# A change to a kernel

A Trainium2 kernel in raw Bass. Each change is traced through the code before it is run; then its result is given, and at the end why.

## The inputs

From the reference program:

~~~python
D_MODEL = 1024
BATCH = 1
SEQ = 256
DEPTH = 1
HEAD_DIM = 64
N_HEADS_TOTAL = D_MODEL // HEAD_DIM
N_HEADS_MOBA = N_HEADS_TOTAL // 2
N_HEADS_SWA = N_HEADS_TOTAL - N_HEADS_MOBA
N_KV_SWA = 2
GQA_GROUP = N_HEADS_SWA // N_KV_SWA
MIX_WIDTH = N_HEADS_TOTAL * HEAD_DIM
MOBA_BLOCK = 256
MOBA_TOPK = 3
MOBA_QCHUNK = 16
SWA_WINDOW = 128
N_BUCKETS = 32
MAX_DISTANCE = 128
D_FF = 4 * D_MODEL
EPS = 1e-6
W_A = N_HEADS_MOBA * HEAD_DIM
W_QB = N_HEADS_SWA * HEAD_DIM
W_KVB = N_KV_SWA * HEAD_DIM
D_IN = 3 * W_A + W_QB + 2 * W_KVB
MIX_WIDTH_2 = 256
CONV_K = 3
GMLP_GROUPS = 4
GMLP_CHUNK = 128
SB_HEADS = MIX_WIDTH_2 // HEAD_DIM
FOX_HEADS = MIX_WIDTH_2 // HEAD_DIM
Q_BLOCK = 128
N_BRANCH = 4
FFN_HIDDEN = -(-8 * D_MODEL // (3 * 256)) * 256
IN_SPLIT_SIZES = (MIX_WIDTH_2, MIX_WIDTH_2, MIX_WIDTH_2, 2 * MIX_WIDTH_2, MIX_WIDTH_2, MIX_WIDTH_2, MIX_WIDTH_2,
                  MIX_WIDTH_2, MIX_WIDTH_2, MIX_WIDTH_2, FOX_HEADS, N_BRANCH * D_MODEL)
def setup_inputs(seed=0):
    out = dict(first_inputs(seed))
    for name, value in second_inputs(seed + 1).items():
        if name != "x":
            out[name + "_2"] = value
    return out
def setup_inputs(seed=0):
    import zlib
    import numpy as np
    out = dict(_drawn_inputs(seed))
    spreads = {}
    factors = {'sinks': 6.327,
     'b1': 5.465,
     'b2': 8.0,
     'gmlp_ln_g_2': 6.344,
     'gmlp_ln_b_2': 26.21,
     'fox_q_norm_g_2': 8.0,
     'fox_k_norm_g_2': 8.0,
     'b_spatial_2': 3.483,
     'norm_ffn_g_2': 3.115}
    for name, (base, spread) in spreads.items():
        noise = np.random.default_rng([zlib.crc32(name.encode()), seed]).standard_normal(out[name].shape)
        drawn = base * np.exp(spread * noise) if base else spread * noise
        out[name] = __import__('jax').numpy.asarray(drawn.astype(out[name].dtype))
    for name, factor in factors.items():
        out[name] = (out[name] * factor).astype(out[name].dtype)
    return out
~~~

## The kernel

This version passes the check below. Parts that the changes do not touch are left out, as marked.

~~~python
import numpy as np
import concourse.bass as bass
from concourse import mybir
from contextlib import ExitStack
P = 128
ROWS = 256
RT = ROWS // P
D = 1024
KT = D // P
HD = 64
SCALE = HD ** -0.5
EPS = 1e-6
NEG = -1e30
BIG = 3e38
N_HEADS = 16
N_MOBA = 8
# ... lines 17 to 23 left out
D_FF = 4 * D
MIX = 256
FF2 = 2816
N_BRANCH = 4
UNIT = 1024
RING = 4
FIRST_RING = 6
AHEAD = 3
# ... lines 32 to 38 left out
C_GATE = C_F + 4
# ... lines 40 to 47 left out
U_PROJ2 = U_DOWN1 + D_FF // P
U_GB = U_PROJ2 + 22
U_OUT2 = U_GB + N_BRANCH * (KT + 2)
U_UP2 = U_OUT2 + KT
U_DOWN2 = U_UP2 + 2 * FF2 // P
U_END = U_DOWN2 + FF2 // P
ADA_FIRST = 2 * KT
# ... lines 55 to 57 left out
def ada_units_after(u):
    first = ADA_FIRST + sum(ada_after(v) for v in range(u))
# ... lines 60 to 69 left out
BIAS_AFTER = [5, 19]
# ... lines 71 to 83 left out
ROWS_OUT1, ROWS_DOWN1, ROWS_GATE0, ROWS_OUT2, ROWS_DOWN2 = 0, 1, 2, 10, 11
# ... lines 85 to 87 left out
N_IN1, N_Y1, N_FF1, N_Y2, N_MIX, N_FF2 = range(6)
RSTD_ORDER = [(N_IN1, 0), (N_IN1, 1), (N_Y1, 0), (N_FF1, 0), (N_Y1, 1), (N_FF1, 1),
              (N_Y2, 0), (N_MIX, 0), (N_Y2, 1), (N_MIX, 1), (N_FF2, 0), (N_FF2, 1)]
SQUARE_ORDER = [(n, r) for n in (N_IN1, N_FF1, N_MIX, N_FF2) for r in range(RT)]
X_PROJ1, X_UP1, X_PROJ2, X_OUT2, X_UP2 = range(5)
# ... lines 93 to 110 left out
def build_program(nc, a):
# ... lines 112 to 129 left out
    out_dram = a["out"][0].rearrange("(r p) n -> p r n", p=P)
    bias_dram = nc.dram_tensor("bias_by_distance", [N_HEADS, COPIES, DIST], f32, kind="Internal").ap()
    ctx = ExitStack()
    with ctx:
        def sb(name, shape, dt=f32, scope=ctx):
            return scope.enter_context(nc.sbuf_tensor(name, shape, dt))
        def sem(name):
            return ctx.enter_context(nc.semaphore(name))
        raw_align = sb("raw_align", [P, 480])
        raw = sb("raw", [P, RING, UNIT])
        wh = sb("wh", [P, RING, UNIT], f32r)
        wl = sb("wl", [P, RING, UNIT], f32r)
        xT = sb("xT", [P, KT, 2 * ROWS], f32r)
        x_eps = sb("x_rows", [P, RT, D + 16])[:, :, 0:D + 1]
        x = x_eps[:, :, 0:D]
        xr = sb("rows_tmp", [P, RT, D])
# ... lines 146 to 156 left out
        G1 = sb("G1", [P, D])
        G2 = sb("G2", [P, D])
        b2row = sb("b2row", [1, D])
        ident = sb("ident", [P, P])
        ones = sb("ones", [P, P])
# ... lines 162 to 165 left out
        mhalf = sb("mhalf", [P, 16])
# ... lines 167 to 180 left out
        ss = sb("ss", [P, 6, RT, 2])
        ms = sb("ms", [P, 6, RT])
        rstd = sb("rstd", [P, 6, RT])
# ... lines 184 to 202 left out
        with ExitStack() as s1:
            hid = sb("hid", [P, D_FF // P, 2 * ROWS], f32r, s1)
# ... lines 205 to 228 left out
        acc = [ctx.enter_context(nc.psum_tensor(f"acc{i}", [P, 512], f32)) for i in range(4)]
        aux = [ctx.enter_context(nc.psum_tensor(f"aux{i}", [P, 512], f32)) for i in range(4)]
        first_full = [sem(f"first_full{i}") for i in range(FIRST_RING)]
        raw_full = [sem(f"raw_full{i}") for i in range(RING)]
        rounded, split_ready, unit_done, rows_ready = sem("rounded"), sem("split_ready"), sem("unit_done"), sem("rows_ready")
# ... lines 234 to 246 left out
        ss_ready, rstd_ready, normed, resid = sem("ss_ready"), sem("rstd_ready"), sem("normed"), sem("resid")
# ... lines 248 to 263 left out
        ln_stat, ln_rstd_ready, vn_ready, gmix_done, yb_ready, yb_psum = (sem(n) for n in ("ln_stat", "ln_rstd_ready", "vn_ready", "gmix_done", "yb_ready", "yb_psum"))
        y_ready = sem("y_ready")
        xc_ready, conv_ready = sem("xc_ready"), sem("conv_ready")
        fx_stat, fx_rstd_ready, fx_normed, fx_psum, fxT_ready = (sem(n) for n in ("fx_stat", "fx_rstd_ready", "fx_normed", "fx_psum", "fxT_ready"))
        z_psum, z_abs, z_exp, z_ln, sp_made, sp_masked = (sem(n) for n in ("z_psum", "z_abs", "z_exp", "z_ln", "sp_made", "sp_masked"))
# ... lines 269 to 274 stand in the diff
        def raw_slot(r):
            return raw[:, r, :] if r < RING else raw_more[:, r - RING, :]
        def col_src(w, col):
            return w[:, :, col:col + P]
        def proj1_col(k):
# ... lines 280 to 290 left out
        def _(sp):
# ... lines 292 to 297 left out
            def slot_free(place):
                if place >= FIRST_RING:
                    kind, i = STREAM[place - FIRST_RING]
                    sp.wait_ge(ada_used if kind == "ada" else split_ready, i + 1)
            def free(u):
                sp.wait_ge(split_ready, u - RING + 1)
            for place, (kind, k) in enumerate(STREAM):
                slot_free(place)
                slot, done = raw_slot(place % FIRST_RING), first_full[place % FIRST_RING]
# ... lines 307 to 321 left out
                if kind == "w" and k in BIAS_AFTER:
                    sp.wait_ge(dist_stored, 16)
                    half = BIAS_AFTER.index(k)
# ... lines 325 to 357 left out
            for k, (form, col, g) in enumerate(PROJ2):
                free(U_PROJ2 + k)
                if form == "narrow":
                    sp.dma_start(slot2(U_PROJ2 + k), w_in2[:, 2 * g:2 * g + 2, col:col + 512]).then_inc(full(U_PROJ2 + k), 16)
                else:
                    sp.dma_start(slot8(U_PROJ2 + k), col_src(w_in2, col)).then_inc(full(U_PROJ2 + k), 16)
            for n in range(N_BRANCH):
                u0 = U_GB + n * (KT + 2)
                for k in range(KT + 2):
                    free(u0 + k)
                    if k < KT:
                        src = w_in2_rows[P * k:P * (k + 1), C_GATE + D * n:C_GATE + D * (n + 1)]
                    else:
                        src = w_branch[n, P * (k - KT):P * (k - KT + 1), :]
                    sp.dma_start(raw[:, slot_of(u0 + k), :], src).then_inc(full(u0 + k), 16)
                if n == 0:
                    sp.wait_ge(normed, 3 * RT)
                    sp.dma_start(G1[:, :], a["norm_ffn_g_2"][0].partition_broadcast(P)).then_inc(gain_loaded, 16)
            for k in range(KT):
                free(U_OUT2 + k)
                sp.dma_start(raw[:, slot_of(U_OUT2 + k), :], w_out2[P * k:P * (k + 1), :]).then_inc(full(U_OUT2 + k), 16)
            with sp.Fori(0, FF2 // P // 2) as i:
                for k in range(RING):
                    free(U_UP2 + RING * i + k)
                    sp.dma_start(slot8(U_UP2 + k), w_up2[:, :, bass.ds(2 * P * i + FF2 * (k % 2) + P * (k // 2), P)])\
                        .then_inc(full(U_UP2 + k), 16)
# ... lines 384 to 394 stand in the diff
            def link(ins):
                steps[0] += 1
                ins.then_inc(pool_step, 1)
                pool.wait_ge(pool_step, steps[0])
            def rsqrt(out, tmp, in_, scale, n, done):
                link(nc.gpsimd.tensor_scalar(tmp, in_, scale, EPS, ALU.mult, ALU.add))
                nc.gpsimd.tensor_tensor(out, tmp, mhalf[:, 0:n], ALU.pow).then_inc(done, 1)
            nc.gpsimd.memset(ada_sum[:, D * C_SC1:D * (C_SC1 + 1)], 0.0).then_inc(ada_zeroed, 1)
            link(nc.gpsimd.memset(ident[:, :], 0.0))
            nc.gpsimd.affine_select(out=ident[:, :], in_=ident[:, :], compare_op=ALU.not_equal, fill=1.0, base=0,
                                    pattern=[[-1, P]], channel_multiplier=1).then_inc(consts_made, 1)
            nc.gpsimd.memset(x_eps[:, :, D:D + 1], (EPS * D) ** 0.5)
# ... lines 407 to 428 left out
            def norm_rstd(n, r):
                mean = ss[:, n, r, 0:1]
                if n in (N_Y1, N_Y2):
                    mean = ms[:, n, r:r + 1]
                    squared = 4 * (N_Y1, N_Y2).index(n) + 2 * r
                    pool.wait_ge(bank_squared, squared + 1)
                    link(nc.gpsimd.tensor_scalar(mean, ss[:, n, r, 0:1], 1.0, EPS, ALU.mult, ALU.add))
                    pool.wait_ge(bank_squared, squared + 2)
                    link(nc.gpsimd.tensor_tensor(mean, mean, ss[:, n, r, 1:2], ALU.add))
                else:
                    pool.wait_ge(ss_ready, SQUARE_ORDER.index((n, r)) + 1)
                nc.gpsimd.tensor_tensor(rstd[:, n, r:r + 1], mean, mhalf[:, 0:1], ALU.pow).then_inc(rstd_ready, 1)
# ... lines 441 to 447 left out
            nc.gpsimd.tensor_tensor(G2[:, :], G2[:, :], xr[:, 1, :], ALU.mult).then_inc(gain_scaled, 1)
# ... lines 449 to 466 left out
            for p in range(2):
                for b in range(2):
                    pool.wait_ge(sp_made, 2 * p + b + 1)
                    diag = probs[:, b, 0:384].rearrange("p (b q) -> p b q", b=3)[:, 0:3:2, :]
                    nc.gpsimd.affine_select(out=diag, in_=diag, compare_op=ALU.is_gt, fill=0.0, base=0,
                                            pattern=[[0, 2], [1, P]], channel_multiplier=-1).then_inc(sp_masked, 1)
                for b in range(2):
                    pool.wait_ge(w_exped, 2 * p + b + 1)
# ... lines 475 to 482 stand in the diff
            def round_unit(full, raw_unit, wait_full, wait_free, s):
                act.wait_ge(full, wait_full)
                if wait_free is not None:
                    act.wait_ge(unit_done, wait_free)
                A(wh[:, s, :], raw_unit, ACT.Copy).then_inc(rounded, 1)
            def round_static(u):
                if u < U_END:
                    r, count = raw_place(u)
                    full = (first_full if u < U_UP1 else raw_full)[r]
                    round_unit(full, raw_slot(r), 16 * count, u - RING + 1 if u >= RING else None, slot_of(u))
            def round_looped(u0, i, k):
                s, count = raw_place(u0 + k)
                round_unit(raw_full[s], raw_slot(s), 16 * count + 16 * i, u0 + k - RING + 1 + RING * i, s)
            junk = [t[:, 0:D + 1] for t in (act_all, val_all)]
            def square_rows(n, r):
                A(junk[r if n == N_IN1 else 1], x_eps[:, r, :], ACT.Square, scale=D ** -0.5, accum_out=ss[:, n, r, 0:1]).then_inc(ss_ready, 1)
            def square_banks(n, r, rows, u_last):
                for c in range(2):
                    g = 2 * r + c
                    if g < 3:
                        act.wait_ge(rows_ready, 3 * rows + g + 1)
                    else:
                        act.wait_ge(unit_done, u_last + 1)
                    A(junk[0][:, 512 * c:512 * (c + 1)], acc[g][:, :], ACT.Square, scale=D ** -0.5, accum_out=ss[:, n, r, c:c + 1])\
                        .then_inc(bank_squared, 1)
            def from_transposed(t, r, kts, scale, bias=None):
                for kt in kts:
# ... lines 510 to 515 left out
                    src = aux[2 * r + kt // 4][:, P * (kt % 4):P * (kt % 4 + 1)]
# ... lines 517 to 529 left out
            def from_transposed_both(t, scale, bias, units):
                for kt in range(KT):
# ... lines 532 to 535 left out
                    A(tmpT[:, kt % 4, :], aux[kt // 2][:, ROWS * (kt % 2):ROWS * (kt % 2) + ROWS], ACT.Identity,
                      scale=scale[:, kt:kt + 1], bias=bias[:, kt:kt + 1]).then_inc(tmpT_done, 2)
# ... lines 538 to 574 left out
            for kt in range(KT):
                act.wait_ge(mod_psum, kt // 4 + 1)
                A(junk[0][:, P * kt:P * (kt + 1)], acc[kt // 4][:, P * (kt % 4):P * (kt % 4 + 1)], ACT.Identity,
                  accum_out=modT[:, M_SH1 + kt:M_SH1 + kt + 1]).then_inc(shift_summed, 1)
# ... lines 579 to 601 left out
            def exp_head(h):
                for r in range(RT):
                    act.wait_ge(scored, 2 * h + r + 1)
                    lo, n = (0, 128) if r == 0 else (129, 256)
# ... lines 606 to 610 left out
                    A(probs[:, b, lo:lo + n], logits[:, b, lo:lo + n], ACT.Exp, bias=nmax[:, h, r:r + 1], scale=-1.0,
                      accum_out=lsum[:, h, r:r + 1]).then_inc(exped, 1)
# ... lines 613 to 617 left out
            def copy_probsT(h):
# ... lines 619 to 622 left out
                src = aux[2] if h < N_HEADS else aux[1 + b]
# ... lines 624 to 661 left out
            with act.Fori(0, D_FF // P // RING) as i:
                for k in range(RING):
                    round_looped(U_UP1 + AHEAD, i, k)
                    act.wait_ge(unit_done, U_UP1 + k + 1 + RING * i)
                    act.wait_ge(hid_ready, RING * i + k + 1)
                    A(act_t[:, k, :], acc[k][:, 0:ROWS], ACT.Relu, bias=vT[:, bass.ds(V_B1 + k + RING * i, 1)]).then_inc(acc_free, 1)
                    act.wait_ge(acc_free, F_PROJ1 + k + 1 + RING * i)
                    A(hid[:, RING * i + k, 0:ROWS], act_t[:, k, :], ACT.Square).then_inc(hid_hi, 1)
                    if k == 1:
                        act.wait_ge(g2_used, i + 1)
                        act.dma_start(xr[:, 0, :], w_ada_rows[bass.ds(P * i, P), D * C_G2:]).then_inc(g2_full, 16)
            with act.Fori(0, D_FF // P // RING - 1) as i:
                for k in range(RING):
                    round_looped(U_DOWN1 + AHEAD, i, k)
            round_static(U_PROJ2 - 1)
            gain_rows(1)
            act.wait_ge(ws_psum, 1)
            A(wspT[:, :, :], aux[2][:, :].rearrange("p (g t) -> p g t", g=4), ACT.Copy).then_inc(ws_copied, 1)
            act.wait_ge(late_loaded, 16 * 6)
            A(wfh[:, :, :], wf[:, :, :], ACT.Copy).then_inc(wf_split, 1)
            square_banks(N_Y2, 0, ROWS_DOWN1, U_PROJ2 - 1)
            round_static(U_PROJ2)
            act.wait_ge(resid, 3)
            square_rows(N_MIX, 0)
            round_static(U_PROJ2 + 1)
# ... lines 687 to 695 stand in the diff
                    round_static(U_PROJ2 + k + AHEAD)
                act.wait_ge(unit_done, U_PROJ2 + k + 1)
                if k == 3:
                    for r in range(RT):
                        A(gu[:, r, :], acc[r][:, :], ACT.Gelu_apprx_tanh).then_inc(acc_free, 1)
                elif 4 <= k < 6:
                    A(sbT[:, k - 4, :], acc[k - 2][:, 0:ROWS], ACT.Copy, scale=SCALE).then_inc(acc_free, 1)
                elif 6 <= k < 8:
                    A(sbT[:, k - 4, :], acc[k - 6][:, 0:ROWS], ACT.Copy).then_inc(acc_free, 1)
                elif k == 11:
                    for r in range(RT):
                        A(svq[:, r, :], acc[2 + r][:, :], ACT.Copy).then_inc(acc_free, 1)
                elif k == 15:
                    for r in range(RT):
                        A(fkv[:, r, :], acc[r][:, :], ACT.Copy).then_inc(acc_free, 1)
                elif 16 <= k < 20:
                    A(cbc[:, k - 16, :], acc[(2, 3, 0, 1)[k - 16]][:, 0:ROWS], ACT.Copy).then_inc(acc_free, 1)
            def softplus_exps(p):
# ... lines 714 to 718 left out
                for b in range(2):
                    act.wait_ge(z_abs, 2 * p + b + 1)
                    A(logits[:, b, 0:384], logits[:, b, 0:384], ACT.Exp, scale=-1.0).then_inc(z_exp, 1)
# ... lines 722 to 725 left out
            for n in range(N_BRANCH):
                for k in range(KT + 2):
# ... lines 728 to 742 left out
                    for step, p in steps_at(ACT_STEPS, i):
# ... lines 744 to 764 left out
                        elif step == "FTQ" or step == "FTK":
# ... lines 766 to 768 left out
                            A(fT[:, 2 * s:2 * s + 2, :], aux[3 - s][:, :].rearrange("p (t n) -> p t n", t=2), ACT.Identity,
                              scale=gain).then_inc(fxT_ready, 1)
# ... lines 771 to 786 left out
                                copy_probsT(N_HEADS + 2 * p + b)
            from_transposed_plain(X_OUT2, 0)
            round_static(U_OUT2 + AHEAD)
            from_transposed_plain(X_OUT2, 1)
            for k in range(RING, KT):
# ... lines 792 to 803 stand in the diff
                    act.wait_ge(unit_done, U_UP2 + k + 1 + RING * i)
                    act.wait_ge(hid_ready, RING + D_FF // P + 2 * i + k // 2 - 1)
                    A(act_t[:, k, :], acc[k][:, ROWS:], ACT.Copy).then_inc(part_copied, 1)
                    if k % 2 == 1:
                        act.wait_ge(acc_free, F_PROJ2 + RING * i + k)
                        A(act_t[:, k - 1, :], val_t[:, k - 1, :], ACT.Silu).then_inc(silu_done, 1)
            for k in range(FF2 // P):
                round_static(U_DOWN2 + k + AHEAD)
        @block.vector
        def _(dve):
            V = nc.vector
            steps = [0]
            def link(ins):
                steps[0] += 1
                ins.then_inc(dve_step, 1)
                dve.wait_ge(dve_step, steps[0])
            def low_unit(wait, r, s):
                dve.wait_ge(rounded, wait)
                V.tensor_tensor(wl[:, s, :], raw_slot(r), wh[:, s, :].bitcast(f32), ALU.subtract).then_inc(split_ready, 1)
# ... lines 823 to 825 left out
            def split(dst, src, done):
                link(V.tensor_copy(dst[:, 0:ROWS], src))
                V.tensor_tensor(dst[:, ROWS:], src, dst[:, 0:ROWS].bitcast(f32), ALU.subtract).then_inc(done, 1)
            def normalise(n, r):
                dve.wait_ge(rstd_ready, RSTD_ORDER.index((n, r)) + 1)
                V.tensor_scalar(xr[:, r, :], x[:, r, :], rstd[:, n, r:r + 1], None, ALU.mult).then_inc(normed, 1)
            def scaled_rows(r, count):
                dve.wait_ge(gain_loaded, 16 * count)
                dve.wait_ge(dve_step, steps[0])
                dve.wait_ge(resid, 2 * RT + r + 1)
                link(V.tensor_tensor(xr[:, r, :], x[:, r, :], G1[:, :], ALU.mult))
            def normalise_scaled(n, r):
                dve.wait_ge(rstd_ready, RSTD_ORDER.index((n, r)) + 1)
                V.tensor_scalar(xr[:, r, :], xr[:, r, :], rstd[:, n, r:r + 1], None, ALU.mult).then_inc(normed, 1)
            def normalise_by_rows(n, r, count):
                dve.wait_ge(gain_loaded, 16 * count)
                dve.wait_ge(rstd_ready, RSTD_ORDER.index((n, r)) + 1)
                V.scalar_tensor_tensor(out=xr[:, r, :], in0=x[:, r, :], scalar=rstd[:, n, r:r + 1], in1=G1[:, :],
                                       op0=ALU.mult, op1=ALU.mult).then_inc(normed, 1)
            def low_columns(t, r, half):
                dve.wait_ge(tmpT_done, X_COUNT * t + KT * r + 4 * half + 4)
                hi, lo = (xT[:, 4 * half:4 * half + 4, o + P * r:o + P * (r + 1)] for o in (0, ROWS))
                V.tensor_tensor(lo, aux[2 * r + half][:, :].rearrange("p (t n) -> p t n", t=4), hi.bitcast(f32), ALU.subtract)\
                    .then_inc(xT_ready, 4)
            def split_columns(t, r, kts, n):
                for kt in kts[::n]:
                    dve.wait_ge(tmpT_done, X_COUNT * t + KT * r + kt + n)
                    src = tmpT[:, kt % 4:kt % 4 + n, P * r:P * (r + 1)]
                    hi, lo = (xT[:, kt:kt + n, o + P * r:o + P * (r + 1)] for o in (0, ROWS))
                    link(V.tensor_copy(hi, src))
                    V.tensor_tensor(lo, src, hi.bitcast(f32), ALU.subtract).then_inc(xT_ready, n)
            def split_both(t, units):
                for kt in range(0, KT, 2):
                    dve.wait_ge(tmpT_done, X_COUNT * t + 2 * kt + 4)
                    src, dst = tmpT[:, kt % 4:kt % 4 + 2, :], xT[:, kt:kt + 2, :]
                    link(V.tensor_copy(dst[:, :, 0:ROWS], src))
                    V.tensor_tensor(dst[:, :, ROWS:], src, dst[:, :, 0:ROWS].bitcast(f32), ALU.subtract).then_inc(xT_ready, 4)
                    if kt + 1 in units:
                        low_static(units[kt + 1])
            def gated(n, r, c, gain):
                dve.wait_ge(bank_squared, 4 * (N_Y1, N_Y2).index(n) + 2 * r + c + 1)
                cols = slice(512 * c, 512 * (c + 1))
                ins = V.tensor_tensor(xr[:, r, cols], acc[2 * r + c][:, :], gain[:, cols], ALU.mult)
                if c == 1:
                    link(ins)
            def gated_residual(n, r):
                dve.wait_ge(rstd_ready, RSTD_ORDER.index((n, r)) + 1)
                V.scalar_tensor_tensor(out=x[:, r, :], in0=xr[:, r, :], scalar=rstd[:, n, r:r + 1], in1=x[:, r, :],
                                       op0=ALU.mult, op1=ALU.add).then_inc(resid, 1)
            def plain_residual(r, rows, u_last, half_done=None):
                for c in range(2):
                    g = 2 * r + c
                    if g < 3:
                        dve.wait_ge(rows_ready, 3 * rows + g + 1)
                    else:
                        dve.wait_ge(unit_done, u_last + 1)
                    xs = x[:, r, 512 * c:512 * (c + 1)]
                    ins = V.tensor_tensor(xs, acc[g][:, :], xs, ALU.add)
                    if half_done is not None:
                        ins.then_inc(half_done, 1)
                    elif c == 1:
                        ins.then_inc(resid, 1)
# ... lines 888 to 893 stand in the diff
            V.tensor_copy(vT[:, 0:V_EARLY], aux[0][:, 0:V_EARLY]).then_inc(vec_ready, 1)
            dve.wait_ge(c_ready, 1)
            dve.wait_ge(ada_bias, 16)
            def ada(i):
                chunk, kt = divmod(i, KT)
# ... lines 899 to 902 left out
                sums = ada_sum[:, D * chunk:D * (chunk + 1)]
                V.scalar_tensor_tensor(out=sums, in0=raw_slot(place % FIRST_RING), scalar=cT[:, kt:kt + 1], in1=sums,
                                       op0=ALU.mult, op1=ALU.add).then_inc(ada_used, 1)
            for i in range(ADA_FIRST):
                ada(i)
            def sum_columns(dst, banks, count, halves=(0, 1)):
                for half in halves:
                    dve.wait_ge(mod_psum, count + half + 1)
# ... lines 911 to 914 left out
            V.scalar_tensor_tensor(out=A1[:, :], in0=modT[:, M_SC1:M_SC1 + KT], scalar=1.0, in1=vT[:, V_N0:V_N0 + KT],
                                   op0=ALU.add, op1=ALU.mult).then_inc(mod_ready, 1)
# ... lines 917 to 919 left out
            V.tensor_scalar(nsink[:, :], sinks[:, :], -1.0, None, ALU.mult).then_inc(nsink_made, 1)
# ... lines 921 to 925 left out
            def score_head(h, bias):
                b = h % 2
                bank = aux[b] if h < N_HEADS else (aux[0], aux[3])[b]
                first = nsink[:, h - N_MOBA:h - N_MOBA + 1] if N_MOBA <= h < N_HEADS else big[:, 0:1]
# ... lines 930 to 998 left out
            with dve.Fori(0, D_FF // P // RING) as i:
                for k in range(RING):
                    low_unit(U_UP1 + AHEAD + k + 1 + RING * i, slot_of(U_UP1 + AHEAD + k), slot_of(U_UP1 + AHEAD + k))
                    dve.wait_ge(acc_free, F_PROJ1 + k + 1 + RING * i)
                    V.tensor_tensor(val_t[:, k, :], act_t[:, k, :], act_t[:, k, :], ALU.mult).then_inc(hid_sq, 1)
# ... lines 1004 to 1009 left out
                V.scalar_tensor_tensor(out=G2[:, :], in0=xr[:, 0, :], scalar=cT[:, bass.ds(i, 1)], in1=G2[:, :],
                                       op0=ALU.mult, op1=ALU.add).then_inc(g2_used, 1)
            with dve.Fori(0, D_FF // P // RING - 1) as i:
                for k in range(RING):
                    low_unit(U_DOWN1 + AHEAD + k + 1 + RING * i, slot_of(U_DOWN1 + AHEAD + k), slot_of(U_DOWN1 + AHEAD + k))
            dve.wait_ge(wf_split, 1)
            V.tensor_tensor(wfl[:, :, :], wf[:, :, :], wfh[:, :, :].bitcast(f32), ALU.subtract).then_inc(wf_split, 1)
            V.tensor_scalar(gqs[:, :], vT[:, V_GQ:V_GQ + 1], SCALE, None, ALU.mult)
            dve.wait_ge(g_ready, 4)
            low_static(U_PROJ2 - 1)
            gated(N_Y2, 0, 0, G2)
            gated(N_Y2, 0, 1, G2)
            gated_residual(N_Y2, 0)
            low_static(U_PROJ2)
# ... lines 1024 to 1036 stand in the diff
            for k in range(22):
                if k >= 1:
                    low_static(U_PROJ2 + k + AHEAD)
                if k == 5:
                    for r in range(RT):
                        dve.wait_ge(acc_free, F_UP1 + r + 1)
                        link(V.bn_stats(bnst[:, r, :], gu[:, r, MIX:]))
                        V.bn_aggr(bnag[:, r, :], bnst[:, r, :]).then_inc(ln_stat, 1)
                if k == 7:
                    for r in range(RT):
                        dve.wait_ge(ln_rstd_ready, r + 1)
                        link(V.tensor_scalar(vn[:, r, :], gu[:, r, MIX:], bnag[:, r, 0:1], ln_rstd[:, r:r + 1],
                                             ALU.subtract, ALU.mult))
                        link(V.tensor_tensor(vn[:, r, :], vn[:, r, :], lng[:, :], ALU.mult))
                        V.tensor_tensor(vn[:, r, :], vn[:, r, :], lnb[:, :], ALU.add).then_inc(vn_ready, 1)
# ... lines 1052 to 1082 left out
            for n in range(N_BRANCH):
                for k in range(KT + 2):
# ... lines 1085 to 1087 left out
                    else:
                        for r in range(RT):
                            for g in (2 * r, 2 * r + 1):
# ... lines 1091 to 1094 left out
                                half = slice(512 * (g % 2), 512 * (g % 2) + 512)
# ... lines 1096 to 1104 left out
                    for step, p in steps_at(DVE_STEPS, i):
                        if step == "GMIX":
                            dve.wait_ge(gmix_done, 1)
                            for g in range(4):
                                cols = slice(HD * g, HD * (g + 1))
                                ins = V.scalar_tensor_tensor(out=yb[:, :, cols],
# ... lines 1111 to 1133 left out
                        elif step == "ARG":
                            for b in range(2):
                                dve.wait_ge(arg_psum, 2 * p + b + 1)
                                dve.wait_ge(z_copied, 2 * p + b + 1)
                                V.tensor_tensor(logits[:, b, 0:384], aux[1 + b][:, 0:384], z_sb[b], ALU.add).then_inc(arg_made, 1)
# ... lines 1139 to 1151 left out
            low_static(U_OUT2 + AHEAD - 1)
            merge(N_BRANCH - 1, 1)
            low_static(U_OUT2 + AHEAD)
            split_columns(X_OUT2, 0, range(4, KT), 4)
            split_columns(X_OUT2, 1, range(KT), 4)
            for k in range(RING, KT):
                low_static(U_OUT2 + k)
            plain_residual(0, ROWS_OUT2, U_UP2 - 1)
# ... lines 1160 to 1169 stand in the diff
            low_static(U_UP2 + 1)
            low_static(U_UP2 + 2)
            with dve.Fori(0, FF2 // P // 2) as i:
                for k in range(RING):
                    low_unit(U_UP2 + AHEAD + k + 1 + RING * i, slot_of(U_UP2 + AHEAD + k), slot_of(U_UP2 + AHEAD + k))
                    dve.wait_ge(part_copied, RING * i + k + 1)
                    V.tensor_tensor(val_t[:, k, :], acc[k][:, 0:ROWS], act_t[:, k, :], ALU.add).then_inc(acc_free, 1)
                    if k % 2 == 1:
# ... lines 1178 to 1180 left out
                        V.tensor_tensor(val_t[:, k, :], val_t[:, k, :], act_t[:, k - 1, :], ALU.mult).then_inc(gate_up_done, 1)
                        dve.wait_ge(gate_up_done, t + 1)
                        V.tensor_copy(hid[:, t, 0:ROWS], val_t[:, k, :]).then_inc(hid_sq, 1)
                        dve.wait_ge(hid_sq, D_FF // P + t + 1)
                        V.tensor_tensor(hid[:, t, ROWS:], val_t[:, k, :], hid[:, t, 0:ROWS].bitcast(f32),
# ... lines 1186 to 1193 stand in the diff
            def transpose(out, in_, n=P):
                return mm(out, in_, ident[0:n, 0:n], start=True, stop=True, is_transpose=True)
            def col_unit(u, wait, bank, moving, waits=None):
                s = slot_of(u)
                pe.wait_ge(split_ready, wait)
                for kt in range(KT):
                    if waits is not None:
                        pe.wait_ge(xT_ready, waits(kt))
                    w = slice(P * kt, P * (kt + 1))
                    hi, lo = moving[:, kt, 0:ROWS], moving[:, kt, ROWS:]
                    mm(bank[:, 0:ROWS], wh[:, s, w], hi, start=(kt == 0), stop=False)
                    mm(bank[:, 0:ROWS], wh[:, s, w], lo, start=False, stop=False)
                    ins = mm(bank[:, 0:ROWS], wl[:, s, w], hi, start=False, stop=(kt == KT - 1))
                ins.then_inc(unit_done, 1)
            def both_unit(u, wait, bank, moving, waits=None):
                s = slot_of(u)
                pe.wait_ge(split_ready, wait)
                for kt in range(KT):
                    if waits is not None:
                        pe.wait_ge(xT_ready, waits(kt))
                    w = slice(P * kt, P * (kt + 1))
                    mm(bank[:, :], wh[:, s, w], moving[:, kt, :], start=(kt == 0), stop=False, skip_group_check=True)
                    ins = mm(bank[:, 0:ROWS], wl[:, s, w], moving[:, kt, 0:ROWS], start=False, stop=(kt == KT - 1),
                             skip_group_check=True)
# ... lines 1218 to 1226 stand in the diff
                for j in range(2):
                    ins = three(bank[:, :], still[:, 2 * g + j, :], r, s, slice(512 * j, 512 * (j + 1)),
                                g == 0 and j == 0, g == 3 and j == 1)
                return ins
            def narrow_unit(u, g, banks, still):
                narrow_half(u, g, banks[0], still, 0)
                narrow_half(u, g, banks[1], still, 1).then_inc(unit_done, 1)
            def wide_half(u, still, r, first, last, bank_wait=None):
                s = slot_of(u)
                pe.wait_ge(split_ready, u + 1)
                for g in (2 * r, 2 * r + 1):
                    if bank_wait is not None:
                        pe.wait_ge(bank_wait[0], bank_wait[1] + g + 1)
                    ins = three(acc[g][:, :], still, r, s, slice(512 * (g % 2), 512 * (g % 2) + 512), first, last)
                    if last and g < 3:
                        ins.then_inc(rows_ready, 1)
                return ins
            def wide_unit(u, still, first, last, bank_wait=None):
                wide_half(u, still, 0, first, last, bank_wait)
                wide_half(u, still, 1, first, last, bank_wait).then_inc(unit_done, 1)
            def wide_rows(u0, still, ks, r, first, last):
                for k in ks:
# ... lines 1249 to 1257 stand in the diff
            def to_columns_both(src, t, wait):
                for r in range(RT):
                    pe.wait_ge(wait, r + 1)
                    for kt in range(KT):
                        ins = transpose(aux[kt // 2][:, ROWS * (kt % 2) + P * r:ROWS * (kt % 2) + P * (r + 1)],
                                        src[:, r, P * kt:P * (kt + 1)])
# ... lines 1264 to 1267 left out
            def transpose_sums(chunk, banks):
                for t in range(KT):
                    lo = D * chunk + P * t
# ... lines 1271 to 1273 left out
            def sums_to_rows(sums):
                for half in range(2):
                    mm(aux[half][:, :], ones[:, :], sums[:, 512 * half:512 * (half + 1)], start=True, stop=True).then_inc(g_psum, 1)
            def spin(bank, n):
                for _ in range(n):
                    mm(bank[:, 0:ROWS], ident[:, :], upper[:, 0:ROWS], start=True, stop=True)
# ... lines 1280 to 1283 left out
            mm(aux[1][0:N_HEADS, 0:DIST], relw[:, :], onehot[:, :], start=True, stop=True).then_inc(dist_done, 1)
# ... lines 1285 to 1407 left out
            pe.wait_ge(resid, RT)
            spin(acc[0], 2)
            with pe.Fori(0, D_FF // P // RING) as i:
                for k in range(RING):
                    pe.wait_ge(acc_free, F_PROJ1 - RING + k + 1 + RING * i)
                    col_unit(U_UP1 + k, U_UP1 + k + 1 + RING * i, acc[k], xT, columns_ready(X_UP1) if k == 0 else None)
            n_hid = D_FF // P
            for k in range(n_hid - RING):
                pe.wait_ge(hid_ready, RING + k + 1)
                wide_unit(U_DOWN1 + k, hid[:, k, :], k == 0, False, (acc_free, F_UP1 - RING) if k == 0 else None)
                if k == n_hid // 2:
# ... lines 1419 to 1425 stand in the diff
                ins = transpose(aux[2][:, P * g:P * (g + 1)], wsp[:, g, :])
            ins.then_inc(ws_psum, 1)
            pe.wait_ge(hid_ready, RING + n_hid)
            for r in range(RT):
                wide_rows(U_DOWN1, lambda k: hid[:, k, :], range(n_hid - RING, n_hid), r, None, n_hid - 1)
            pe.wait_ge(g_ready, 4)
# ... lines 1432 to 1438 stand in the diff
                    pe.wait_ge(xT_ready, X_COUNT * X_PROJ2 + KT * r + 2 * k + 2)
                    ins = narrow_half(U_PROJ2 + k, k, acc[r], xT, r)
                    if r == 0 and k == 2:
                        to_columns(xr, 1, X_PROJ2, normed, 2 * RT + 2)
                    if r == 1:
                        ins.then_inc(unit_done, 1)
            pe.wait_ge(resid, 2 * RT)
            for k in range(4, 22):
                u = U_PROJ2 + k
# ... lines 1448 to 1462 left out
                if k == 17:
                    pe.wait_ge(wf_split, 2)
                    pe.wait_ge(tmpT_done, X_COUNT * (X_PROJ2 + 1))
                    o = aux[1][0:4, 0:ROWS]
                    for kt in range(KT):
                        hi, lo = xT[:, kt, 0:ROWS], xT[:, kt, ROWS:]
# ... lines 1469 to 1472 left out
            for n in range(N_BRANCH):
                for k in range(KT + 2):
# ... lines 1475 to 1484 left out
                    else:
                        if k == KT:
                            done, count = ((conv_ready, 2), (y_ready, 2), (sb_ready, 2), (fox_ready, 2))[n]
                            pe.wait_ge(done, count)
                        wide_unit(u, yT[:, 2 * n + k - KT, :], k == KT, k == KT + 1, (sig_done, 4 * n) if k == KT else None)
                    for step, p in steps_at(PE_STEPS, i):
# ... lines 1491 to 1512 left out
                        elif step == "FTQ" or step == "FTK":
# ... lines 1514 to 1517 left out
                            for t in range(2):
                                for r in range(RT):
                                    src = (svq[:, r, 256 + P * t:256 + P * (t + 1)], fkv[:, r, P * t:P * (t + 1)])[s]
# ... lines 1521 to 1564 left out
            spin(aux[3], 2)
            to_columns(merged, 0, X_OUT2, merged_ready, 4 * (N_BRANCH - 1) - RT)
            spin(aux[3], 3)
            for r in range(RT):
                for k in range(RING):
                    if k % 4 == 0:
                        pe.wait_ge(xT_ready, X_COUNT * X_OUT2 + KT * r + 4)
                    ins = wide_half(U_OUT2 + k, xT[:, k, :], r, k == 0, False)
                    if r == 0 and k == 0:
                        to_columns(merged, 1, X_OUT2, merged_ready, 4 * (N_BRANCH - 1))
                    if r == 1:
# ... lines 1576 to 1588 stand in the diff
                    both_unit(U_UP2 + k, U_UP2 + k + 1 + RING * i, acc[k], xT, columns_ready(X_UP2) if k == 0 else None)
            n_hid = FF2 // P
            for k in range(n_hid - RING):
# ... lines 1592 to 1599 stand in the diff
    exact = N_BUCKETS // 2
    large = exact + (np.log(np.maximum(n, 1).astype(np.float32) / exact) / np.float32(np.log(MAX_DISTANCE / exact))
                     * (N_BUCKETS - exact)).astype(np.int32)
    bucket = np.where(n < exact, n, np.minimum(large, N_BUCKETS - 1))
    t = np.zeros((WMASK_ROW + 1, DIST), np.float32)
# ... lines 1605 to 1628 left out
~~~

## The check

Each version is built for the chip and then run in the instruction-level simulator with its race detector on. The run must end, and the outputs must be finite and agree with the reference within bounds. A version can fail by a data race, a semaphore race, a deadlock, NaN or inf, wrong values, a read of memory that it has not written, or a refusal by the build. The simulator fills memory that was never written with NaN and refuses most reads of bytes that still belong to an earlier tile. The race detector takes semaphore waits and drains, with what follows from them, as order. Queue order serves between TensorE's matmuls and transposes, except in the row-tile case below; on another engine it does not order a compute instruction's write after an earlier compute instruction's read, whatever the distance. It also counts as data races, when nothing orders them, two engines on one PSUM bank and 32-partition quadrant, reads included; two matmuls from different row tiles of one tiling mode into one bank and quadrant; and two Pool instructions in which different Q7 cores both read or both write the same 16 partitions, the cores being counted from each operand's start partition. A wait on an engine's compute instruction covers its earlier compute instructions. Most reads of SBUF or PSUM bytes last written under another tensor's name are refused, padding included.

## Change 1, to the kernel above

~~~diff
--- before.py
+++ after.py
@@ -269,6 +269,7 @@
         arg_psum, w_exped, w_masked, pvs_done, sb_ready, fox_ready = (sem(n) for n in ("arg_psum", "w_exped", "w_masked", "pvs_done", "sb_ready", "fox_ready"))
         dve_step, pool_step = sem("dve_step"), sem("pool_step")
         out_ready, out_done = sem("out_ready"), sem("out_done")
+        quarter_ready, resid_part, rows_scaled = sem("quarter_ready"), sem("resid_part"), sem("rows_scaled")
         block = ctx.enter_context(nc.Block())
         def slot_of(u):
             return u % RING
@@ -384,11 +385,11 @@
             for k in range(FF2 // P):
                 free(U_DOWN2 + k)
                 sp.dma_start(raw[:, slot_of(U_DOWN2 + k), :], w_down2[P * k:P * (k + 1), :]).then_inc(full(U_DOWN2 + k), 16)
-            for g in range(2 * RT):
-                sp.wait_ge(out_ready, g + 1)
-                cols = slice(512 * (g % 2), 512 * (g % 2) + 512)
-                sp.dma_start(out_dram[:, g // 2, cols], x[:, g // 2, cols]).then_inc(out_done, 16)
-            sp.wait_ge(out_done, 16 * 2 * RT)
+            pieces = [(0, 0, 512), (0, 512, D), (1, 0, 512), (1, 512, 768), (1, 768, D)]
+            for i, (r, lo, hi) in enumerate(pieces):
+                sp.wait_ge(out_ready, i + 1)
+                sp.dma_start(out_dram[:, r, lo:hi], x[:, r, lo:hi]).then_inc(out_done, 16)
+            sp.wait_ge(out_done, 16 * len(pieces))
         @block.gpsimd
         def _(pool):
             steps = [0]
@@ -475,8 +476,10 @@
                     diag = probsT[:, b, :].rearrange("p (b q) -> p b q", b=3)[:, 0:3:2, :]
                     nc.gpsimd.affine_select(out=diag, in_=diag, compare_op=ALU.is_gt, fill=0.0, base=0,
                                             pattern=[[0, 2], [1, P]], channel_multiplier=-1).then_inc(w_masked, 1)
-            for r in range(RT):
-                norm_rstd(N_FF2, r)
+            norm_rstd(N_FF2, 0)
+            pool.wait_ge(ss_ready, len(SQUARE_ORDER) + 1)
+            link(nc.gpsimd.tensor_tensor(ms[:, N_FF2, 1:2], ss[:, N_FF2, 1, 0:1], ss[:, N_FF2, 1, 1:2], ALU.add))
+            nc.gpsimd.tensor_tensor(rstd[:, N_FF2, 1:2], ms[:, N_FF2, 1:2], mhalf[:, 0:1], ALU.pow).then_inc(rstd_ready, 1)
         @block.scalar
         def _(act):
             A = nc.scalar.activation
@@ -687,9 +690,9 @@
             square_banks(N_Y2, 1, ROWS_DOWN1, U_PROJ2 - 1)
             round_static(U_PROJ2 + 2)
             high_columns(X_PROJ2, 0)
+            round_static(U_PROJ2 + 3)
             act.wait_ge(resid, 4)
             square_rows(N_MIX, 1)
-            round_static(U_PROJ2 + 3)
             high_columns(X_PROJ2, 1)
             for k in range(22):
                 if k >= 1:
@@ -792,12 +795,20 @@
                 round_static(U_OUT2 + k)
             act.wait_ge(resid, 5)
             square_rows(N_FF2, 0)
-            for k in range(AHEAD):
+            for k in range(AHEAD - 1):
                 round_static(U_UP2 + k)
             high_columns(X_UP2, 0)
-            act.wait_ge(resid, 6)
-            square_rows(N_FF2, 1)
+            for i, (done, count, lo, hi) in enumerate([(resid_part, 2, 0, 768), (resid, 6, 768, D + 1)]):
+                act.wait_ge(done, count)
+                A(junk[1][:, lo:hi], x_eps[:, 1, lo:hi], ACT.Square, scale=D ** -0.5, accum_out=ss[:, N_FF2, 1, i:i + 1])\
+                    .then_inc(ss_ready, 1)
+            act.wait_ge(rows_scaled, 1)
+            act.wait_ge(rstd_ready, RSTD_ORDER.index((N_FF2, 1)) + 1)
+            for half in range(2):
+                cols = slice(512 * half, 512 * (half + 1))
+                A(xr[:, 1, cols], xr[:, 1, cols], ACT.Copy, scale=rstd[:, N_FF2, 1:2]).then_inc(normed, 1)
             high_columns(X_UP2, 1)
+            round_static(U_UP2 + AHEAD - 1)
             with act.Fori(0, FF2 // P // 2) as i:
                 for k in range(RING):
                     round_looped(U_UP2 + AHEAD, i, k)
@@ -888,6 +899,13 @@
                     else:
                         steps[0] += 1
                         ins.then_inc(dve_step, 1)
+            def residual_in_parts(rows, u_last, quarters, part_done, all_done):
+                parts = [(2, 0, 512, rows_ready, 3 * rows + 3), (3, 512, 768, quarter_ready, quarters), (3, 768, D, unit_done, u_last + 1)]
+                for g, lo, hi, ready, count in parts:
+                    dve.wait_ge(ready, count)
+                    xs = x[:, 1, lo:hi]
+                    V.tensor_tensor(xs, acc[g][:, lo % 512:lo % 512 + hi - lo], xs, ALU.add)\
+                        .then_inc(all_done if hi == D else part_done, 1)
             V.memset(ada_sum[:, D * C_SH1:D * (C_SH1 + 1)], 0.0).then_inc(ada_zeroed, 1)
             V.memset(val_t[:, :, :], 0.0).then_inc(hid_ready, RING)
             dve.wait_ge(vec_cols, 1)
@@ -1024,13 +1042,13 @@
             normalise_by_rows(N_MIX, 0, 2)
             low_static(U_PROJ2 + 1)
             gated(N_Y2, 1, 0, G2)
+            low_columns(X_PROJ2, 0, 0)
             gated(N_Y2, 1, 1, G2)
-            low_columns(X_PROJ2, 0, 0)
             gated_residual(N_Y2, 1)
             low_columns(X_PROJ2, 0, 1)
             low_static(U_PROJ2 + 2)
+            normalise_by_rows(N_MIX, 1, 2)
             low_static(U_PROJ2 + 3)
-            normalise_by_rows(N_MIX, 1, 2)
             low_columns(X_PROJ2, 1, 0)
             low_columns(X_PROJ2, 1, 1)
             V.memset(xcp[:, :, 0:2], 0.0)
@@ -1160,10 +1178,10 @@
             scaled_rows(0, 3)
             normalise_scaled(N_FF2, 0)
             low_static(U_UP2)
-            plain_residual(1, ROWS_OUT2, U_UP2 - 1)
-            scaled_rows(1, 3)
+            residual_in_parts(ROWS_OUT2, U_UP2 - 1, 1, resid_part, resid)
+            dve.wait_ge(resid, 2 * RT + 2)
+            V.tensor_tensor(xr[:, 1, :], x[:, 1, :], G1[:, :], ALU.mult).then_inc(rows_scaled, 1)
             low_columns(X_UP2, 0, 0)
-            normalise_scaled(N_FF2, 1)
             low_columns(X_UP2, 0, 1)
             low_columns(X_UP2, 1, 0)
             low_columns(X_UP2, 1, 1)
@@ -1186,8 +1204,8 @@
                                         ALU.subtract).then_inc(hid_ready, 1)
             for k in range(FF2 // P):
                 low_static(U_DOWN2 + k + AHEAD)
-            for r in range(RT):
-                plain_residual(r, ROWS_DOWN2, U_END - 1, out_ready)
+            plain_residual(0, ROWS_DOWN2, U_END - 1, out_ready)
+            residual_in_parts(ROWS_DOWN2, U_END - 1, 2, out_ready, out_ready)
         @block.tensor
         def _(pe):
             mm = nc.tensor.matmul
@@ -1218,9 +1236,9 @@
                 ins.then_inc(unit_done, 1)
             def three(bank, still, r, s, cols, first, last):
                 hi, lo = still[:, P * r:P * (r + 1)], still[:, ROWS + P * r:ROWS + P * (r + 1)]
-                mm(bank, hi, wh[:, s, cols], start=first, stop=False)
-                mm(bank, hi, wl[:, s, cols], start=False, stop=False)
-                return mm(bank, lo, wh[:, s, cols], start=False, stop=last)
+                mm(bank, hi, wh[:, s, cols], start=first, stop=False, skip_group_check=True)
+                mm(bank, hi, wl[:, s, cols], start=False, stop=False, skip_group_check=True)
+                return mm(bank, lo, wh[:, s, cols], start=False, stop=last, skip_group_check=True)
             def narrow_half(u, g, bank, still, r):
                 s = slot_of(u)
                 pe.wait_ge(split_ready, u + 1)
@@ -1249,9 +1267,24 @@
                     ins = wide_half(u0 + k, still(k), r, k == first, k == last)
                     if r == RT - 1:
                         ins.then_inc(unit_done, 1)
-            def to_columns(src, r, t, wait, count):
-                pe.wait_ge(wait, count)
+            def last_rows_bank2(u0, still, ks):
+                for k in ks:
+                    pe.wait_ge(split_ready, u0 + k + 1)
+                    ins = three(acc[2][:, :], still(k), 1, slot_of(u0 + k), slice(0, 512), False, k == ks[-1])
+                ins.then_inc(rows_ready, 1)
+            def last_rows_bank3(u0, still, ks):
+                for q in range(2):
+                    for k in ks:
+                        ins = three(acc[3][:, 256 * q:256 * (q + 1)], still(k), 1, slot_of(u0 + k),
+                                    slice(512 + 256 * q, 768 + 256 * q), False, k == ks[-1])
+                        if q == 1:
+                            ins.then_inc(unit_done, 1)
+                        elif k == ks[-1]:
+                            ins.then_inc(quarter_ready, 1)
+            def to_columns(src, r, t, wait, count, half_count=None):
                 for kt in range(KT):
+                    if kt % 4 == 0:
+                        pe.wait_ge(wait, count if kt or half_count is None else half_count)
                     ins = transpose(aux[2 * r + kt // 4][:, P * (kt % 4):P * (kt % 4 + 1)], src[:, r, P * kt:P * (kt + 1)])
                     if kt % 4 == 3:
                         ins.then_inc(nt_ready, 1)
@@ -1419,7 +1452,8 @@
                     pe.wait_ge(late_loaded, 16 * 6)
                 if n_hid // 2 <= k < n_hid // 2 + 4:
                     g = k - n_hid // 2
-                    mm(acc[g][:, :], ones[0:1, 0:P], b2row[0:1, 512 * (g % 2):512 * (g % 2) + 512], start=False, stop=False)
+                    mm(acc[g][:, :], ones[0:1, 0:P], b2row[0:1, 512 * (g % 2):512 * (g % 2) + 512], start=False, stop=False,
+                       skip_group_check=True)
             pe.wait_ge(gain_scaled, 2)
             sums_to_rows(G2)
             for g in range(4):
@@ -1432,7 +1466,7 @@
             pe.wait_ge(ws_copied, 1)
             spin(aux[3], 2)
             to_columns(xr, 0, X_PROJ2, normed, 2 * RT + 1)
-            spin(aux[3], 4)
+            spin(aux[3], 2)
             pe.wait_ge(resid, RT + 1)
             for r in range(RT):
                 for k in range(4):
@@ -1576,13 +1610,14 @@
                         ins.then_inc(unit_done, 1)
             pe.wait_ge(xT_ready, X_COUNT * (X_OUT2 + 1))
             wide_rows(U_OUT2, lambda k: xT[:, k, :], range(RING, KT), 0, None, KT - 1)
-            wide_rows(U_OUT2, lambda k: xT[:, k, :], range(RING, KT - 1), 1, None, KT - 1)
+            wide_rows(U_OUT2, lambda k: xT[:, k, :], range(RING, KT - 2), 1, None, KT - 1)
+            last_rows_bank2(U_OUT2, lambda k: xT[:, k, :], (KT - 2, KT - 1))
             to_columns(xr, 0, X_UP2, normed, 3 * RT + 1)
-            wide_rows(U_OUT2, lambda k: xT[:, k, :], range(KT - 1, KT), 1, None, KT - 1)
-            spin(aux[3], 8)
-            to_columns(xr, 1, X_UP2, normed, 3 * RT + 2)
+            last_rows_bank3(U_OUT2, lambda k: xT[:, k, :], (KT - 2, KT - 1))
+            spin(aux[3], 5)
+            to_columns(xr, 1, X_UP2, normed, 3 * RT + 3, 3 * RT + 2)
             pe.wait_ge(resid, 3 * RT)
-            spin(acc[0], 2)
+            spin(acc[0], 1)
             with pe.Fori(0, FF2 // P // 2) as i:
                 for k in range(RING):
                     pe.wait_ge(acc_free, F_PROJ2 - RING + k + 1 + RING * i)
@@ -1592,8 +1627,9 @@
                 pe.wait_ge(hid_ready, RING + D_FF // P + k + 1)
                 wide_unit(U_DOWN2 + k, hid[:, k, :], k == 0, False, (acc_free, F_PROJ2 + 2 * n_hid - 4) if k == 0 else None)
             pe.wait_ge(hid_ready, RING + D_FF // P + n_hid)
-            for r in range(RT):
-                wide_rows(U_DOWN2, lambda k: hid[:, k, :], range(n_hid - RING, n_hid), r, None, n_hid - 1)
+            wide_rows(U_DOWN2, lambda k: hid[:, k, :], range(n_hid - RING, n_hid), 0, None, n_hid - 1)
+            last_rows_bank2(U_DOWN2, lambda k: hid[:, k, :], range(n_hid - RING, n_hid))
+            last_rows_bank3(U_DOWN2, lambda k: hid[:, k, :], range(n_hid - RING, n_hid))
 def bucket_table():
     dist = 255 - np.arange(DIST)
     n = np.maximum(dist, 0)
~~~

### Trace

1. The hunks in order:
 - New semaphores `quarter_ready`, `resid_part`, `rows_scaled`.
 - SP: the output goes out in five pieces instead of four.
 - Pool: the N_FF2 row 1 statistic becomes a sum of two parts in `ms`.
 - ACT, PROJ2: `round_static(U_PROJ2 + 3)` moves up.
 - ACT, UP2: row 1 squares are split at 768, ACT normalises `xr[:, 1]` in place, and the last rounding moves down.
 - DVE: new `residual_in_parts`.
 - DVE, PROJ2: two reorderings.
 - DVE, UP2: row 1 is scaled without normalising.
 - DVE, end: row 1 output is taken in parts.
 - PE: group-check flags in `three` and the b2row matmul; `last_rows_bank2`, `last_rows_bank3`; a two-step wait in `to_columns`; fewer spins; new tails for OUT2 and DOWN2.

2. Output pieces. `plain_residual(0, ..., out_ready)` gives counts 1 and 2, and `residual_in_parts` gives 3, 4, 5 for columns 0:512, 512:768, 768:1024. SP waits i+1 for i=0..4 on the same ranges, then 80 on `out_done`. All `out_ready` increments come from DVE. The counts match.

3. Pool statistic. Does the count of `ss_ready` fit? SQUARE_ORDER has 8 entries. The two ACT parts raise it to 8 and 9, and Pool waits for `len + 1` = 9. The parts read 0:768 and 768:1025 with `accum_out` in `ss[..., 0:1]` and `[..., 1:2]`, so the epsilon column is in the second part. Pool adds them, `link` waits for completion, and `pow` raises `rstd_ready` to 12, which is what `RSTD_ORDER.index((N_FF2, 1)) + 1` = 12 asks for. Every byte read is written first.

4. PROJ2 reorderings. Can ACT's earlier rounding of U_PROJ2+3 block? It needs `unit_done` at U_PROJ2, the end of DOWN1, which precedes the PROJ2 work on PE. It also needs raw data, which SP sends once `split_ready` reaches U_PROJ2. DVE reaches that with `low_static(U_PROJ2 - 1)`, earlier. On DVE, `low_columns(X_PROJ2, 0, 0)` between the two `gated` calls waits on ACT's `high_columns(X_PROJ2, 0)`, which comes after `square_banks(N_Y2, 1)`. ACT's squares wait on PE and not on the second `gated`. `normalise_by_rows(N_MIX, 1, 2)` waits for Pool, fed by ACT's `square_rows(N_MIX, 1)`, which needs resid 4 from DVE's earlier `gated_residual`. No cycle.

5. UP2 roundings. With RING=4, U_UP2+k waits `unit_done` at U_UP2-3+k. k=0 and k=1 need OUT2 units 0..4 and 0..5. PE finishes unit 5 in `wide_rows(..., range(RING, KT - 2), 1, ...)` before the `to_columns` for row 0. k=2 needs unit 6, done in bank 3's second quarter, and it is now issued after `high_columns(X_UP2, 1)`. DVE calls `low_static(U_UP2 + 2)` after `low_columns(X_UP2, 1, 1)`. The order agrees on both engines.

6. `normed`. DVE's row 0 normalisation gives 7 (3*RT+1). ACT gives 8 and 9. Could ACT's increments stand in for DVE's seventh? ACT waits `rows_scaled` 1, raised by a later DVE compute instruction, and a wait on an engine's compute instruction covers its earlier compute ones. So 7 precedes 8. PE waits 8 for kt=0 and 9 for kt=4, each covering the 512 columns it transposes. `xr[:, 1]` is written by DVE after `wait_ge(resid, 6)`, and ACT reads it after `rows_scaled`.

7. ACT's `Copy` with a per-partition scale: the Trainium skill on ScalarE describes scale as an immediate or a [128,1] pointer operand. `rstd[:, N_FF2, 1:2]` is such an operand in SBUF. The printed lines show nothing against it for Copy.

8. OUT2 tail counts. Row 0 runs k=4..7, and at k=7 g=0 and g=1 each raise `rows_ready`. `last_rows_bank2` over (6, 7) raises it a third time. DVE waits 3*rows+3. `unit_done`: units 4 and 5 from `wide_rows`, 6 and 7 from quarter q=1, so the final value is U_UP2, equal to u_last+1. The waits can be met. `last_rows_bank3` has no `split_ready` wait of its own, but `last_rows_bank2` already waited for both units. Splitting the accumulation by columns without `start` keeps the has_written bits, so the sums are right.

9. Bank 3 over time. For q=0 PE writes `acc[3][:, 0:256]`, with `quarter_ready` raised at k=7. For q=1 PE continues at once with k=6 and k=7:
 `ins = three(acc[3][:, 256 * q:256 * (q + 1)], ...)`
 Six matmuls go into columns 256:512 of the same bank. DVE's part is `(3, 512, 768, quarter_ready, quarters)`: it waits `quarter_ready` 1 and then reads `acc[3][:, 0:256]`.
 Does anything order that read with q=1? The inner loop holds no `pe.wait_ge`, and no PE wait names `resid_part`. DVE waits only for the first quarter; `unit_done` at u_last+1 is awaited after this read. The columns are disjoint, but `acc3` is [P, 512] fp32 = 2048 bytes per partition, one full bank, and both sides span all 128 partitions, hence all four quadrants.

10. Is a disjoint column range enough? The Trainium skill on PSUM says no: a different address in the same bank and quadrant still collides, TensorE write against VectorE read included, and the rule is to guard by bank and quadrant. The check counts this as a data race too. The OUT2 pair is unordered in both directions.

11. DOWN2 repeats it: `quarter_ready` 2, then twelve q=1 matmuls into `acc[3][:, 256:512]` beside the same DVE read. For comparison, bank 2's read waits on `rows_ready` after all its matmuls, and bank 3's last part waits on `unit_done`. Only the middle part is exposed.

12. Earlier things. The PROJ2 changes precede OUT2 and closed. The group-check flags change no operand. `spin(aux[3], 5)` writes a bank whose earlier reader, ACT for X_OUT2 row 1, ended before `xT_ready` X_COUNT*(X_OUT2+1), which PE awaited. `spin(acc[0], 1)` follows resid 6.

13. Weighing: no count stalls, no byte is unwritten, and the arithmetic agrees. The access that remains is DVE's read of the lower half of bank `acc3`, released by `quarter_ready` while PE still has matmuls for the upper half, first in OUT2. It is unordered on every schedule. The expected first failure is a data race reported as a PSUM bank conflict. A smaller chance remains that the builder objects to some operand first.

Verdict before the run: it fails with a data race (chance of passing: 4 in 100).

### Result

The version failed with a data race.

~~~text
PsumBankConflict: PSUM bank conflict (core 0): DVE READ(acc3) and the earlier PE WRITE(acc3) both use PSUM bank 3, partitions 0-31, and nothing orders them: the earlier instruction is PE instruction #2992 and engine DVE is only synchronized with PE instructions through #2986.
Prior Instruction I-5790 :  PE Matmult out=[dt.float32@acc3_set+256:[[512, 128], [1, 256]]] in=[dt.float32r@wh_set+3840:[[4096, 128], [1, 256]], dt.float32r@xT_set+3968:[[4096, 128], [1, 128]]] start_tensor_calc=False stop_tensor_calc=True tile_size=(128, 128) tile_position=(0, 0)  update:S[unit_done]++1
Current Instruction I-2773 : DVE TensorTensor wait:S[quarter_ready]>=1 out=[dt.float32@x_rows_set+1552:[[2080, 128], [1, 256]]] in=[dt.float32@acc3_set:[[512, 128], [1, 256]], dt.float32@x_rows_set+1552:[[2080, 128], [1, 256]]] op=AluOpType.add  update:S[resid_part]++1
~~~

## Trying a fix

Steps 9 to 11 found this: PE #2992, the sixth q=1 matmul into `acc3`, lies beyond #2986, the last that DVE's `quarter_ready` wait covers. The middle read needs the whole bank finished; `unit_done` supplies that in OUT2 and DOWN2 without stalling PE.

~~~diff
--- before.py
+++ after.py
@@ -901,5 +901,5 @@
                         ins.then_inc(dve_step, 1)
             def residual_in_parts(rows, u_last, quarters, part_done, all_done):
-                parts = [(2, 0, 512, rows_ready, 3 * rows + 3), (3, 512, 768, quarter_ready, quarters), (3, 768, D, unit_done, u_last + 1)]
+                parts = [(2, 0, 512, rows_ready, 3 * rows + 3), (3, 512, 768, unit_done, u_last + 1), (3, 768, D, unit_done, u_last + 1)]
                 for g, lo, hi, ready, count in parts:
                     dve.wait_ge(ready, count)
~~~

The last q=1 matmul raises `unit_done` to `u_last + 1`, so both reads of bank 3 follow every write there. PE waits for nothing new before that count, so no cycle forms. Increments of `resid_part`, `resid` and `out_ready` keep their counts, and `quarter_ready` merely goes unawaited. The remaining risk is a second fault later in UP2, such as the shared `normed` count or the in-place scaling of `xr`; the traced counts there agree. Chance of passing: 88 in 100.

The patched version passed the check.

The run confirms that waiting for the whole of bank 3 removes the conflict, in OUT2 and in DOWN2, since `residual_in_parts` serves both; the patched version was not run on a chip. This cures the fault. The bank need not be finished for the read as such: by the rule, holding PE's q=1 matmuls until the read has ended would order the pair too. The patch gives up the early middle part: columns 512:768 are no longer added while the q=1 matmuls run. The waits printed show nothing that still awaits `quarter_ready`, and the split over `q` no longer releases a read early.

## Why change 1 failed

The deciding rule stands in the check's text and on the Trainium skill's PSUM page: accesses of two engines need order per bank and 32-partition quadrant, so disjoint columns do not help. Before the change, `plain_residual` waited on `unit_done` at `u_last + 1` before it read bank 3, after all its matmuls.

A chip could be harmed too, whenever the read and the matmuls overlap in time: the page reports `PSUM_COLLISION` and wrong read data.

The trace in hindsight. The verdict before the run was right. Step 9 decided it, by following the q=1 matmuls that no wait holds back, and step 10 applied the bank rule. The failing run reported the OUT2 pair only; the DOWN2 repeat of step 11 is closed by the same line in the patched version. Step 12's earlier reader of `aux[3]` rested on left-out lines, and step 7 left the Copy with a per-partition scale open. The patched version keeps both as they were and passes, which speaks against those doubts for this check. It also keeps the counts of steps 2, 3, 5 and 6.

To carry over. When a PSUM result is drained in column pieces before its bank is finished, list the matmuls still to be issued into the same bank and quadrants and find the wait between them and the drain; disjoint columns of one bank and quadrant give no protection.
